# A change to a kernel

A Trainium2 kernel in Tile. Each change is traced through the code before it is run; then its result is given, and at the end why.

## The inputs

From the reference program:

~~~python
D_MODEL = 1024
BATCH = 1
SEQ = 1024
DEPTH = 1
GRID_W = 64
N_MEM = 256
HEAD_DIM = 64
NA_HEADS = 6
NA_WIDTH = NA_HEADS * HEAD_DIM
NA_WIN_ROWS = 8
NA_WIN_COLS = 16
RW_HEADS = 6
RW_WIDTH = RW_HEADS * HEAD_DIM
DECAY_LORA = 64
AAA_LORA = 64
GATE_LORA = 128
MEM_HEADS = 4
MEM_WIDTH = MEM_HEADS * HEAD_DIM
N_BRANCH = 3
N_EXPERTS = 16
EC_CAPACITY = 2
EXPERT_FF = 2 * D_MODEL
RMS_EPS = 1e-6
GN_EPS = 64e-5
IN_WIDTHS = (NA_WIDTH, NA_WIDTH, NA_WIDTH, RW_WIDTH, RW_WIDTH, RW_WIDTH, DECAY_LORA, AAA_LORA, GATE_LORA, MEM_WIDTH, D_MODEL, D_MODEL, D_MODEL)
D_IN = sum(IN_WIDTHS)
kernel_name = 'hybrid_na_rwkv7_mem_ecmoe_encoder'
~~~

The reference program's inputs, by name, type and shape:

~~~text
x: float32 [1, 1024, 1024]
mem: float32 [1, 256, 1024]
norm_mix_g: float32 [1, 1024]
norm_mem_g: float32 [1, 1024]
w_in: float32 [1, 1024, 5888]
na_rpb: float32 [1, 6, 15, 31]
rw_mu_rkv: float32 [1, 2, 3, 384]
rw_mu_w: float32 [1, 2, 64]
rw_mu_a: float32 [1, 2, 64]
rw_w0: float32 [1, 2, 384]
rw_w2: float32 [1, 2, 64, 384]
rw_a0: float32 [1, 2, 384]
rw_a2: float32 [1, 2, 64, 384]
rw_k_k: float32 [1, 384]
rw_k_a: float32 [1, 384]
rw_r_k: float32 [1, 6, 64]
rw_g2: float32 [1, 128, 384]
rw_ln_g: float32 [1, 384]
rw_ln_b: float32 [1, 384]
w_mem_kv: float32 [1, 1024, 512]
w_branch_na: float32 [1, 384, 1024]
w_branch_rw: float32 [1, 384, 1024]
w_branch_mem: float32 [1, 256, 1024]
w_out: float32 [1, 1024, 1024]
norm_ffn_g: float32 [1, 1024]
w_router: float32 [1, 1024, 16]
w_exp_gate: float32 [1, 16, 1024, 2048]
w_exp_up: float32 [1, 16, 1024, 2048]
w_exp_down: float32 [1, 16, 2048, 1024]
norm_final_g: float32 [1024]
~~~

## The kernel

This version passes the check below. Parts that the changes do not touch are left out, as marked.

~~~python
import math
from contextlib import ExitStack
import numpy as np
import concourse.bass as bass
import concourse.tile as tile
from concourse import mybir
from concourse._compat import with_exitstack
import concourse._compat as _compat
def _warn_once_fixed(msg, *args, **kwargs):
    kwargs.pop("level", None)
_compat.warn_once_per_call_stack = _warn_once_fixed
_compat.log.warn_once_per_call_stack = _warn_once_fixed
# ... lines 13 to 19 left out
I32 = mybir.dt.int32
U32 = mybir.dt.uint32
AF = mybir.ActivationFunctionType
OP = mybir.AluOpType
AX = mybir.AxisListType
PSUM = bass.MemoryType.PSUM
DRAM = bass.MemoryType.DRAM
S = 1024
D = 1024
NM = 256
NE = 16
CAP = 128
FF = 2048
KD = 8
NCH = 2
NT = NCH * 64
NSTEP = S // NT
NB = 12 * NCH
CEXP = math.exp(-0.5)
NEG = -1.0e30
RAWB, SPLB = 14, 4
DGE = 8192
# ... lines 42 to 52 stand in the diff
def shape_constants():
    p = np.arange(128)
    f = np.arange(128)
    ph, fh = p // 64, f // 64
    pt, ft = p % 64, f % 64
    same = ph[:, None] == fh[None, :]
    c = {}
    c["ident"] = (p[:, None] == f[None, :])
    c["cent"] = (p[:, None] == f[None, :]) - same / 64.0
    c["ones128"] = same
    t = np.arange(64)
    strict = t[None, :] > pt[:, None]
    incl = t[None, :] >= pt[:, None]
    c["mscore"] = np.concatenate([strict, incl], 1)
    own = ph[:, None, None] == np.arange(2)[None, :, None]
    c["ownin"] = (own & incl[:, None]).reshape(128, 128)
    c["hsel"] = ph[:, None] == np.arange(2)[None, :]
    e = np.zeros((128, 8, 32))
    for i in range(4):
        for q in range(8):
            e[NB * i:NB * i + NB, q, 4 * q + i] = 1.0
    c["eye32"] = e.reshape(128, 256)
    cols, at = [], {}
    n = 0
    for k_, v in c.items():
        v = np.asarray(v, np.float32)
        at[k_] = (n, n + v.shape[1])
        n += v.shape[1]
        cols.append(v)
    return np.ascontiguousarray(np.concatenate(cols, 1)), at
_CARR, _CAT = shape_constants()
_SCAN = np.ones((128, S // 64, 65), np.float32)
_SCAN[:, :, 0] = 0.0
NL = S // 64 * 65
_PAR = {}
def lay(inputs):
    a = {k: np.asarray(v) for k, v in inputs.items()}
    cm = lambda v: np.ascontiguousarray(v.reshape(-1, v.shape[-1] // 128, 128).transpose(2, 0, 1).reshape(128, -1))
    o = {}
    o["x"] = a["x"][0]
    o["mem"] = a["mem"][0]
    w = a["w_in"][0]
    cut = np.cumsum([0, 384, 384, 384, 384, 384, 384, 64, 64, 128, 256, 1024, 1024, 1024])
    s = lambda i: w[:, cut[i]:cut[i + 1]]
    wt = np.concatenate([s(6), s(7), s(8), s(3), s(4), s(5), s(0), s(1), s(2), s(9), s(10), s(11), s(12)], 1)
    tiles = lambda m: np.ascontiguousarray(m.reshape(m.shape[0] // 128, 128, m.shape[1] // 128, 128).transpose(2, 1, 0, 3))
    o["wt"] = tiles(wt)
# ... lines 100 to 106 stand in the diff
           ("rk", cm(a["rw_r_k"].reshape(1, 384))), ("lng", cm(a["rw_ln_g"])), ("lnb", cm(a["rw_ln_b"])),
           ("gffn", cm(a["norm_ffn_g"]))]
    n = 0
    for k, v in par:
        _PAR[k] = (n, n + v.shape[1])
        n += v.shape[1]
    o["par"] = np.ascontiguousarray(np.concatenate([v for _, v in par], 1))
    o["lora"] = np.ascontiguousarray(np.concatenate([a["rw_w2"][0], a["rw_a2"][0]], 1).transpose(1, 0, 2))
    o["g2"] = a["rw_g2"][0]
    o["gmix"], o["gmem"], o["gffn"], o["gfin"] = a["norm_mix_g"], a["norm_mem_g"], a["norm_ffn_g"], a["norm_final_g"][None]
    o["wr"] = np.ascontiguousarray(a["w_router"][0].reshape(8, 128, 16).transpose(1, 0, 2))
    for n, m in (("wg", "w_exp_gate"), ("wu", "w_exp_up")):
        o[n] = a[m][0].reshape(NE, 2, 4, 128, 4, 512).transpose(0, 4, 1, 3, 2, 5)
# ... lines 120 to 135 stand in the diff
    ir = np.clip(kr[None] - r[:, None] + 7, 0, 14)
    ic = np.clip(kc[None] - c[:, None] + 15, 0, 30)
# ... lines 138 to 144 stand in the diff
    dbg = dbg or {}
    V, A, G, PE, SP = nc.vector, nc.scalar, nc.gpsimd, nc.tensor, nc.sync
    LO, UP = slice(0, 64), slice(64, 128)
    dram = ctx.enter_context(tc.tile_pool(name="dram", bufs=1, space=DRAM))
    def scratch(name, shape):
        if name in dbg:
            return dbg[name]
        t = dram.tile(list(shape), F32, name=name)
        return t
    cp = ctx.enter_context(tc.tile_pool(name="cp", bufs=1))
    cst = cp.tile([128, _CARR.shape[1]], F32, name="cst")
    par = cp.tile([128, T["par"].shape[1]], F32, name="par")
    def C(n):
        return cst[:, _CAT[n][0]:_CAT[n][1]]
    def P_(n, i):
        return par[:, _PAR[n][0] + i:_PAR[n][0] + i + 1]
    ident = C("ident")
    mhalf = cp.tile([128, 16], F32, name="mhalf")
    V.memset(mhalf, -0.5)
    def row_b(name, pool):
        t = pool.tile([128, D], F32, name="grow")
        src = T[name]
        A.dma_start(t, bass.AP(tensor=src.tensor, offset=src.offset, ap=[[0, 128], [1, D]]))
        return t
    pz = [scratch(f"pz{d}", (15, 128, S)) for d in range(2)]
    pl = [scratch(f"pl{d}", (3, 128, NL)) for d in range(2)]
    plat = scratch("plat", (1, 128, S))
    pna = scratch("pna", (9, 128, S))
    pmq = scratch("pmq", (2, 128, S))
    pgt = scratch("pgt", (24, 128, S))
    pkv = scratch("pkv", (4, 128, NM))
    bon = [scratch(f"bon{d}", (3, 128, S)) for d in range(2)]
    yrw = [scratch(f"yrw{d}", (3, 128, S)) for d in range(2)]
    acc = scratch("acc", (S, D))
    h2d = scratch("h2d", (S, D))
    def rinv_of(ss, dst, n, inv_n, eps):
        t = cp.tile([128, 16], F32, name="rinv_t", bufs=2)
        V.tensor_scalar(t[:, :n], ss, inv_n, eps, op0=OP.mult, op1=OP.add)
        G.tensor_tensor(dst, t[:, :n], mhalf[:, :n], op=OP.pow)
    def newton(y, x, t):
        V.tensor_scalar(y.bitcast(I32), x.bitcast(I32), 1, None, op0=OP.logical_shift_right)
        V.tensor_scalar(y.bitcast(I32), y.bitcast(I32), -1, 0x5f3759df, op0=OP.mult, op1=OP.add)
        for _ in range(3):
            V.tensor_mul(t, y, y)
            V.scalar_tensor_tensor(t, t, -0.5, x, op0=OP.mult, op1=OP.mult)
            V.scalar_tensor_tensor(y, t, 1.5, y, op0=OP.add, op1=OP.mult)
    def split(pool, raw, shape, name, bufs, eng=None):
        hi = pool.tile(shape, F32R, name=name + "h", bufs=bufs)
        lo = pool.tile(shape, F32R, name=name + "l", bufs=bufs)
        split_to(hi, lo, raw, eng)
        return hi, lo
    def split_to(hi, lo, src, eng=None):
        if eng:
            eng.tensor_copy(hi, src)
        else:
            A.activation(hi, src, AF.Copy)
        V.tensor_sub(lo, src, hi.bitcast(F32))
    def mm3(out_, k_, K, lh, ll, rh, rl):
        PE.matmul(out_, lh, rh, start=(k_ == 0), stop=False)
        PE.matmul(out_, ll, rh, start=False, stop=False)
        PE.matmul(out_, lh, rl, start=False, stop=(k_ == K - 1))
# ... lines 206 to 211 left out
    def norm_T(pool, tps, src, ntile, grow, hi, lo):
        for i in range(ntile):
            with tc.high_priority(PRI):
                xt = pool.tile([128, D], F32, name="xt", bufs=XTB)
                SP.dma_start(xt, src[i * 128:(i + 1) * 128, :])
            sq = pool.tile([128, D], F32, name="sq", bufs=1)
            ss = pool.tile([128, 2], F32, name="ss", bufs=2)
            A.activation(sq, xt, AF.Square, accum_out=ss[:, 0:1])
# ... lines 220 to 222 left out
            for b in range(2):
                p = tps.tile([128, 512], F32, name="tr", bufs=5)
                for k in range(4):
                    PE.transpose(p[:, k * 128:(k + 1) * 128], h[:, (4 * b + k) * 128:(4 * b + k + 1) * 128], ident)
                split_to(hi[:, 4 * b:4 * b + 4, i * 128:(i + 1) * 128], lo[:, 4 * b:4 * b + 4, i * 128:(i + 1) * 128],
                         p.rearrange("p (k t) -> p k t", k=4))
    def project(rawp, w, j0, j1, rh, rl, n, func, scale, dst):
        for j in range(j0, j1):
            with tc.high_priority(100):
                raw = rawp.tile([128, KD, 128], F32, name="wraw", bufs=3)
                SP.dma_start(raw, w[j])
                wh, wl = split(pp, raw, [128, KD, 128], "w", 2)
            for s0 in range(0, n, 512):
                m = min(512, n)
                p = pbank()
                for k in range(KD):
                    mm3(p[:, :m], k, KD, wh[:, k], wl[:, k], rh[:, k, s0:s0 + m], rl[:, k, s0:s0 + m])
                with tc.high_priority():
                    po = pp.tile([128, 512], F32, name="po", bufs=2)
                    A.activation(po[:, :m], p[:, :m], func, scale=scale)
                SP.dma_start(dst[j - j0][:, s0:s0 + m], po[:, :m])
    hhi = pp.tile([128, KD, S], F32R, name="hhi")
    hlo = pp.tile([128, KD, S], F32R, name="hlo")
    with tc.tile_pool(name="wp", bufs=1, side="right", reuse_waits="tile") as wp:
        with (tc.tile_pool(name="np", bufs=1, side="right", reuse_waits="tile") as npool,
              tc.tile_pool(name="tps", bufs=1, space=PSUM, reuse_waits="tile") as tps):
            mhi = npool.tile([128, KD, NM], F32R, name="mhi")
            mlo = npool.tile([128, KD, NM], F32R, name="mlo")
            gm = npool.tile([128, D], F32, name="gm")
            gx = npool.tile([128, D], F32, name="gx")
            for t, nm in ((gm, "gmem"), (gx, "gmix")):
                A.dma_start(t, bass.AP(tensor=T[nm].tensor, offset=T[nm].offset, ap=[[0, 128], [1, D]]))
                if nm == "gmem":
                    A.dma_start(cst, T["cst"])
                    A.dma_start(par, T["par"])
            norm_T(npool, tps, T["mem"], 2, gm, mhi, mlo)
            norm_T(npool, tps, T["x"], 8, gx, hhi, hlo)
            project(wp, T["wkv"], 0, 4, mhi, mlo, NM, AF.Copy, 1.0, pkv)
        with (tc.tile_pool(name="qp", bufs=1, side="right", reuse_waits="tile") as qp,
              tc.tile_pool(name="qps", bufs=1, space=PSUM, reuse_waits="tile") as qps):
# ... lines 263 to 267 left out
            V.tensor_scalar(hka[:, 3:6], kas, -0.5, 1.0, op0=OP.mult, op1=OP.add)
            omu = qp.tile([128, 18], F32, name="omu")
            V.tensor_scalar(omu, par[:, _PAR["mu"][0]:_PAR["mu"][1]], -1.0, 1.0, op0=OP.mult, op1=OP.add)
            omw = qp.tile([128, 2], F32, name="omw")
            V.tensor_scalar(omw, par[:, _PAR["muwa"][0]:_PAR["muwa"][1]], -1.0, 1.0, op0=OP.mult, op1=OP.add)
# ... lines 273 to 275 left out
            for j in range(3):
                V.tensor_scalar(bork[:, j], C("ones128"), P_("rk", j), None, op0=OP.mult)
            lora = qp.tile([128, 2, 384], F32, name="lora")
            A.dma_start(lora, T["lora"])
            scan = qp.tile([128, NL], F32, name="scan")
            A.dma_start(scan, T["scan"])
# ... lines 282 to 284 left out
            def row(n, name, bufs):
                with tc.high_priority():
                    raw = wp.tile([128, KD, 128], F32, name="wraw", bufs=3)
                    SP.dma_start(raw, T["wt"][n])
                    wh, wl = split(pp, raw, [128, KD, 128], "w", 2)
                pf = qp.tile([128, S + 2], F32, name=name, bufs=bufs)
                G.memset(pf[:, 0:S + 2:S + 1], 0.0)
                for s0 in (0, 512):
                    p = pbank()
                    for k in range(KD):
                        mm3(p, k, KD, wh[:, k], wl[:, k], hhi[:, k, s0:s0 + 512], hlo[:, k, s0:s0 + 512])
                    with tc.high_priority():
                        A.activation(pf[:, 1 + s0:513 + s0], p, AF.Copy)
# ... lines 298 to 318 left out
            for j in range(3):
# ... lines 320 to 332 left out
                for d in range(2):
# ... lines 334 to 340 left out
                    rb = qp.tile([128, 8, 2, 64], F32, name="rb", bufs=1)
# ... lines 342 to 379 left out
    rp = rctx.enter_context(tc.tile_pool(name="rp", bufs=1, side="right", reuse_waits="tile"))
# ... lines 381 to 383 left out
        return rps.tile([128, 3, 128], F32, name="tr", bufs=2)
# ... lines 385 to 388 left out
    V.tensor_scalar(nsel, C("hsel"), -1.0, None, op0=OP.mult)
# ... lines 390 to 411 left out
    def load_unit(u):
# ... lines 413 to 416 left out
        pt = rp.tile([128, 12, NT], F32, name="pt", bufs=2)
        SP.dma_start(pt, pz[d][0:12, :, t0:t0 + NT].rearrange("j p t -> p j t"))
        XV = rp.tile([128, 3, NCH, 64], F32, name="XV", bufs=NU + 1)
# ... lines 420 to 423 left out
    def prep(u):
        ld, pt, XV = raw_in.pop(u)
# ... lines 426 to 439 left out
                V.scalar_tensor_tensor(fl(AR[:, :, :, 1, h]), fl(ch(R)), C("hsel")[:, h:h + 1], fl(E[:, :, :, 1:65]), op0=OP.mult, op1=OP.mult)
# ... lines 441 to 510 left out
    def chain(u):
# ... lines 512 to 519 left out
        def keys(c):
            pt = one()
# ... lines 522 to 530 left out
            A.activation(g[UP, :, :, 0, :], pv[UP, :, None, 0:64].to_broadcast([64, 3, 2, 64]), AF.Copy)
            A.activation(g[LO, :, :, 1, :], pv[LO, :, None, 0:64].to_broadcast([64, 3, 2, 64]), AF.Copy)
            bks[c] = bk
        def decay(c):
            sp = rp.tile([128, 3, 64], F32, name="sp", bufs=2)
            for h, q in enumerate((LO, UP)):
                V.tensor_mul(sp[q], gs[c][q, :, 0, h, :], pc[q, :, c].to_broadcast([64, 3, 64]))
            return sp
        keys(0)
        for h in range(2):
            q = slice(64 * h, 64 * h + 32)
            A.activation(LoT[q, :, :, h, 32:64], LT[q, :, :, 32:64], AF.Copy)
        yield
        for c in range(NCH):
            g = gs[c]
            gn = newG()
            gs.append(gn)
            u0 = chb()
            for j in range(3):
                for h, q in enumerate((LO, UP)):
                    PE.matmul(u0[q, j], AR[:, j, c, 0, h, :], g[:, j, 0, h, :], start=True, stop=True)
            u0s = rp.tile([128, 3, 64], F32, name="u0s", bufs=2)
            A.activation(u0s, u0, AF.Copy)
            sp = decay(c)
            yield
            u1 = chb()
            tb = lambda j: Tb[:, c, j].rearrange("p h t -> p (h t)")
            for j in range(3):
                PE.matmul(u1[:, j], tb(j), u0s[:, j], start=(j == 0), stop=False, skip_group_check=True)
            u1s = rp.tile([128, 3, 64], F32, name="u0s", bufs=2)
            A.activation(u1s, u1, AF.Copy)
            yield
            w = chb()
            for j in range(3):
                PE.matmul(w[:, j], LoT[:, c, j].rearrange("p h t -> p (h t)"), u1s[:, j], start=True, stop=True)
            ws = rp.tile([128, 3, 64], F32, name="u0s", bufs=2)
            A.activation(ws, w, AF.Copy)
            yield
            for j in range(3):
                PE.matmul(u1[:, j], tb(j), ws[:, j], start=False, stop=(j == 2), skip_group_check=True)
            V.tensor_copy(g[LO, :, 1, 0, :], u1[LO])
            A.activation(g[UP, :, 1, 1, :], u1[UP], AF.Copy)
            if c + 1 < NCH:
                keys(c + 1)
            yield
            sn = chb()
            for j in range(3):
                for h, q in enumerate((LO, UP)):
                    PE.matmul(sn[q, j], bks[c][:, j, 64 * h:64 * h + 64], g[:, j, 1, h, :], start=True, stop=True)
            for j in range(3):
                for h, q in enumerate((LO, UP)):
                    V.scalar_tensor_tensor(gn[q, j, 0, h, :], sn[q, j], pc[q, j, c], sp[q, j], op0=OP.mult, op1=OP.add)
            y = chb()
            for j in range(3):
                for h, q in enumerate((LO, UP)):
                    PE.matmul(y[q, j], g[:, j, 0, h, :], AR[:, j, c, 1, h, :], start=(j == 0), stop=False, skip_group_check=True)
            for j in range(3):
                for h, q in enumerate((LO, UP)):
                    PE.matmul(y[q, j], g[:, j, 1, h, :], LBs[c][:, j, h, :], start=False, stop=(j == 2), skip_group_check=True)
            if d == 0:
                dst = ysb[:, :, c * 64:c * 64 + 64]
            else:
                e = NT - 1 - c * 64
                dst = ysb[:, :, e:(e - 64 if e >= 64 else None):-1]
            A.activation(dst, y, AF.Copy)
            yield
        Gst[d] = gs[NCH]
        SP.dma_start(yrw[d][:, :, ta:ta + NT].rearrange("j p t -> p j t"), ysb)
        yield
    def fill_gen():
        jobs = []
        for j0, j1, fn, sc_, dst in ((11, 14, AF.Copy, 0.125, pna[0:3]), (14, 20, AF.Copy, 1.0, pna[3:9]),
                                     (20, 22, AF.Copy, 0.125, pmq), (22, 46, AF.Tanh, 0.5, pgt)):
            jobs += [(j, fn, sc_, dst[j - j0]) for j in range(j0, j1)]
        jobs = jobs[:NFILL]
        raws, ops = {}, {}
        def load(n):
            if n < len(jobs):
                raws[n] = pp.tile([128, KD, 128], F32, name="wraw", bufs=1)
                SP.dma_start(raws[n], T["wt"][jobs[n][0]])
        def prepw(n):
            if n < len(jobs):
                ops[n] = split(pp, raws.pop(n), [128, KD, 128], "w", 2)
        pend = []
        def evac():
            while pend:
                p, n, s0 = pend.pop()
                _, fn, sc_, dst = jobs[n]
                po = pp.tile([128, 512], F32, name="po", bufs=2)
                A.activation(po, p, fn, scale=sc_)
                SP.dma_start(dst[:, s0:s0 + 512], po)
# ... lines 622 to 624 left out
        for n in range(len(jobs)):
            wh, wl = ops.pop(n)
            for s0 in (0, 512):
                p = pbank()
                for k in range(KD):
                    for i, (l, r) in enumerate(((wh, hhi), (wl, hhi), (wh, hlo))):
                        PE.matmul(p, l[:, k], r[:, k, s0:s0 + 512], start=(k == 0 and i == 0), stop=(k == KD - 1 and i == 2))
# ... lines 632 to 636 left out
                        yield
                pend.append((p, n, s0))
        evac()
        while True:
            yield
# ... lines 642 to 644 left out
    with tc.manual_schedule():
        fill = fill_gen()
        tail = 0
        next(fill)
        load_unit(0)
        for _ in range(PRE):
            next(fill)
        rows = done = PRE
        for k in range(-2, len(units)):
            gens = []
            if k >= 0:
                gens.append(chain(k))
            if 0 <= k + 1 < len(units):
                gens.append(t_inverse(k + 1))
            if k + 2 < len(units):
                gens.append(prep(k + 2))
            while gens:
                gens = [g for g in gens if next(g, 0) is None]
                rows += (ROW0 if k < 0 else PER_ROW) if k < len(units) - 2 else (NFILL * 48 - RES - tail) / 28
                tail = done if k < len(units) - 2 else tail
                while done < rows:
                    next(fill)
                    done += 1
        for _ in range(NFILL * 48 + 1 - done):
            next(fill)
    rctx.close()
    rps_ctx.close()
    pre_ctx.close()
    pctx.close()
    yctx = ExitStack()
    aps_ctx = ExitStack()
    aps = aps_ctx.enter_context(tc.tile_pool(name="aps", bufs=1, space=PSUM, reuse_waits="tile"))
    ap = yctx.enter_context(tc.tile_pool(name="ap_", bufs=1, side="right", reuse_waits="tile"))
    mqx = ExitStack()
    mp = mqx.enter_context(tc.tile_pool(name="mq", bufs=1, reuse_waits="tile"))
    yh = mp.tile([128, KD, S], F32R, name="yh")
    yl = mp.tile([128, KD, S], F32R, name="yl")
# ... lines 682 to 688 stand in the diff
        lg = gq.tile([128, S], F32, name="lg")
        SP.dma_start(lg, plat[0])
        its = [(t0, j) for t0 in (0, 512) for j in range(3)]
        ld = {}
        def load(n):
            if n < len(its):
                t0, j = its[n]
                ld[n] = []
                for nm, src in (("y0", yrw[0]), ("y1", yrw[1]), ("b0", bon[0]), ("b1", bon[1])):
                    t = gq.tile([128, 512], F32, name=nm, bufs=2)
                    SP.dma_start(t, src[j][:, t0:t0 + 512])
                    ld[n].append(t)
        load(0)
        yield
        for n, (t0, j) in enumerate(its):
            load(n + 1)
            y0, y1, b0, b1 = ld.pop(n)
            G.tensor_tensor(y0, y0, y1, op=OP.add)
            G.tensor_tensor(b0, b0, b1, op=OP.add)
            if n == 0:
                A.activation(lg, lg, AF.Tanh, scale=0.5)
                G.tensor_scalar(lg, lg, 0.5, 0.5, op0=OP.mult, op1=OP.add)
            yield
            yield
            pcb = abank("gn")
            PE.matmul(pcb, C("cent"), y0, start=True, stop=True)
            A.activation(y1, pcb, AF.Copy)
            A.activation(b1, pcb, AF.Square)
            yield
            pn = abank("gn")
            for i in range(4):
                PE.matmul(pn[:, 2 * i:2 * i + 2], b1[:, i * 128:(i + 1) * 128], C("hsel"), start=True, stop=True)
            rn = gq.tile([128, 8], F32, name="grn", bufs=2)
            rinv_of(pn[:, 0:8], rn, 8, 1.0 / 64, 64e-5)
            rb = gq.tile([128, 8, 64], F32, name="grb", bufs=1)
            yield
            yield
            A.activation(rb, rn[:, :, None].to_broadcast([128, 8, 64]), AF.Copy)
            yield
            pb = abank("gn")
            for i in range(4):
                PE.transpose(pb[:, i * 128:(i + 1) * 128], rb[:, 2 * i:2 * i + 2].rearrange("p h t -> p (h t)"), ident)
            V.tensor_mul(y1, y1, pb)
            yield
            A.activation(y1, y1, AF.Identity, bias=P_("lnb", j), scale=P_("lng", j))
            G.tensor_tensor(y1, y1, b0, op=OP.add)
            pg = abank("gn")
            PE.matmul(pg, g2[:, j * 128:(j + 1) * 128], lg[:, t0:t0 + 512], start=True, stop=True)
            yield
            V.tensor_mul(y1, pg, y1)
            yield
# ... lines 740 to 824 stand in the diff
        vms.append(ap.tile([128, 4, 4, 128], F32, name="VT", bufs=2)[:, 0].rearrange("p (m a) t -> p m (a t)", m=2))
        SP.dma_start(kv, pkv.rearrange("j p t -> p j t"))
# ... lines 827 to 895 stand in the diff
                f, a, b = items[n]
                live[n] = f(a, b)
# ... lines 898 to 906 stand in the diff
                pass
        gqx.close()
    aps_ctx.close()
    yctx.close()
    wbp = mqx.enter_context(tc.tile_pool(name="wbp", bufs=1, reuse_waits="tile"))
    def wbr(dt_):
        with tc.high_priority():
            raw = wbp.tile([128, KD, 128], F32, name="wraw", bufs=2)
            SP.dma_start(raw, T["wbr"][dt_])
            if dt_ >= WB0:
                return split(wbp, raw, [128, KD, 128], "w", 2)
        w = [wbp.tile([128, KD, 128], F32R, name=f"w{v}", bufs=2) for v in "hl"]
        for k in range(0, KD, WBK):
            split_to(*(v[:, k:k + WBK] for v in w), raw[:, k:k + WBK])
        return w
    mctx = ExitStack()
    mps = mctx.enter_context(tc.tile_pool(name="mps", bufs=1, space=PSUM, reuse_waits="tile"))
    rawp = ctx.enter_context(tc.tile_pool(name="rawp", bufs=1, side="right", reuse_waits="tile"))
    wo0 = [[rawp.tile([128, 4, 512], F32R, name=f"raw{2 * v + b}") for b in range(2)] for v in range(2)]
    gs = [[[rawp.tile([128, 4, 512], F32R, name=f"raw{4 + 4 * t + 2 * v + b}") for b in range(2)] for v in range(2)]
          for t in range(2)]
    def mbank(tag="acc", bufs=4):
        return mps.tile([128, 512], F32, name=tag, bufs=bufs)
    def wout_half(n, stage, hs, k0=0, k1=KD):
        for k in range(k0, k1, 2):
            raw = stage.tile([128, KD, 128], F32, name="wraw", bufs=2).rearrange("p (k j) c -> p k (j c)", k=2)
            SP.dma_start(raw, T["wout"][n][:, k:k + 2])
            split_to(*(h[k // 4][:, k % 4:k % 4 + 2] for h in hs), raw)
        return hs
    with tc.tile_pool(name="mt", bufs=1, side="right", reuse_waits="tile") as mt:
        wq = [None, None]
        for dt_ in range(KD):
            wh, wl = wbr(dt_)
            for t0 in range(0, S, 512):
                gt = mt.tile([128, 3, 512], F32, name="gt", bufs=2)
                with tc.high_priority():
                    SP.dma_start(gt, pgt.rearrange("(b d) p t -> d p b t", b=3)[dt_][:, :, t0:t0 + 512])
                m = mt.tile([128, 512], F32, name="m", bufs=1)
                for b, (k0, n) in enumerate(((0, 3), (6, 2), (3, 3))):
                    gb = (0, 2, 1)[b]
                    p = mbank()
                    for k in range(n):
                        mm3(p, k, n, wh[:, k0 + k], wl[:, k0 + k], yh[:, k0 + k, t0:t0 + 512], yl[:, k0 + k, t0:t0 + 512])
                    if b == 0:
                        V.scalar_tensor_tensor(m, gt[:, gb], 1.0, p, op0=OP.add, op1=OP.mult)
                    else:
                        w = mt.tile([128, 512], F32, name="u", bufs=2)
                        V.scalar_tensor_tensor(w, gt[:, gb], 1.0, p, op0=OP.add, op1=OP.mult)
                        G.tensor_tensor(m, m, w, op=OP.add)
                gh, gl = (v[dt_ // 4][:, dt_ % 4] for v in gs[t0 // 512])
                A.activation(gh, m, AF.Copy, scale=0.5)
                V.scalar_tensor_tensor(gl, m, 0.5, gh.bitcast(F32),
                                       op0=OP.mult, op1=OP.subtract)
# ... lines 960 to 963 left out
    def rawt():
        n = nraw[0] % RAWB
        nraw[0] += 1
        return rest.pop(n, None) or (rawp if n < 12 else rawq).tile([128, 2048], F32, name=f"raw{n}")
    def fetch(n, e, f, b):
        raw = rawt()
        SP.dma_start(raw, T[n][e, f, b].rearrange("p a c -> p (a c)"))
        return raw
# ... lines 972 to 982 left out
    affT, affw = (aff[:PH, b * (S // 2):(b + 1) * (S // 2)] for b in range(2))
    G.memset(affT, 0.0)
    with tc.tile_pool(name="tp", bufs=1, reuse_waits="tile") as tp:
        grow = row_b("gffn", tp)
        wr = tp.tile([128, KD, NE], F32, name="wr")
        SP.dma_start(wr, T["wr"])
# ... lines 989 to 993 left out
        for i in range(8):
            SP.dma_start(x2[i], T["x"][i * 128:(i + 1) * 128, :])
        wq[1] = [[tp.tile([128, 4, 512], F32R, name=f"wo1{v}{b}") for b in range(2)] for v in "hl"]
        wrg = tp.tile([128, KD, NE], F32, name="wrg")
        V.tensor_tensor(wrg, wr, par[:, _PAR["gffn"][0]:_PAR["gffn"][1], None].to_broadcast([128, KD, NE]), op=OP.mult)
# ... lines 999 to 1001 left out
        def mm(s_, p, k0, k1):
            n, i = s_ // 8, s_ % 8
            for k in range(k0, k1):
                gh, gl = (v[k // 4][:, k % 4, i % 4 * 128:(i % 4 + 1) * 128] for v in gs[i // 4])
                mm3(p, k, KD, gh, gl,
                    wq[n][0][k // 4][:, k % 4], wq[n][1][k // 4][:, k % 4])
        def add(s_, p):
# ... lines 1009 to 1011 left out
            if n:
                SP.dma_start(acc[i * 128:(i + 1) * 128, :], x2[i])
        def transposed(s_):
            n, i = s_ // 8, s_ % 8
            p = mbank("tr", 2)
            for k in range(4):
                PE.transpose(p[:, k * 128:(k + 1) * 128], x2[i][:, n * 512 + k * 128:n * 512 + (k + 1) * 128], ident)
            hT = tp.tile([128, 4, 128], F32, name="hT", bufs=3)
            A.activation(hT.rearrange("p k t -> p (k t)"), p, AF.Copy)
            aft[s_] = hT
            sq = tp.tile([128, 512], F32, name="sq", bufs=2)
            A.activation(sq, x2[i][:, n * 512:(n + 1) * 512], AF.Square, accum_out=ss[:, i, n:n + 1])
            if n:
                G.tensor_tensor(ss[:, i, 0:1], ss[:, i, 0:1], ss[:, i, 1:2], op=OP.add)
                G.tensor_scalar(ss[:, i, 0:1], ss[:, i, 0:1], 1.0 / D, 1e-6, op0=OP.mult, op1=OP.add)
                G.tensor_tensor(ss[:, i, 2:3], ss[:, i, 0:1], mhalf[:, 0:1], op=OP.pow)
        def logits(s_):
            n, i = s_ // 8, s_ % 8
            hT = aft.pop(s_)
            for k in range(4):
                PE.matmul(pl[:, i], hT[:, k], wrg[:, 4 * n + k], start=(s_ == 0 and k == 0), stop=(s_ == 15 and k == 3),
                          skip_group_check=True)
            if n:
                st = tp.tile([128, 4], F32, name="st", bufs=2)
                af = tp.tile([128, NE], F32, name="af", bufs=2)
                V.tensor_reduce(st[:, 0:1], pl[:, i], axis=AX.X, op=OP.max)
                V.tensor_scalar(st[:, 1:2], st[:, 0:1], ss[:, i, 2:3], -1.0, op0=OP.mult, op1=OP.mult)
                A.activation(af, pl[:, i], AF.Exp, bias=st[:, 1:2], scale=ss[:, i, 2:3], accum_out=st[:, 2:3])
                aft[i] = af, st
        def affinity(i):
            af, st = aft[i]
            V.reciprocal(st[:, 3:4], st[:, 2:3])
            V.tensor_scalar(af, af, st[:, 3:4], None, op0=OP.mult)
        def by_expert(i):
            pa = mps.tile([NE, 128], F32, name="pa", bufs=1)
            PE.transpose(pa, aft.pop(i)[0], ident)
            V.tensor_copy(affT[half[i // 4], i % 4 * 128:(i % 4 + 1) * 128], pa)
        def normalise(i):
# ... lines 1050 to 1053 left out
            else:
                A.activation(h, x2[i], AF.Copy, scale=ss[:, i, 2:3])
                G.tensor_tensor(h, h, grow, op=OP.mult)
                hs.append((i, h))
# ... lines 1058 to 1088 left out
    rawq = ctx.enter_context(tc.tile_pool(name="rawq", bufs=1, side="right", reuse_waits="tile"))
    rest.update((n, rawq.tile([128, 2048], F32, name=f"raw{n}")) for n in range(12, RAWB))
    epx = ExitStack()
    ep = epx.enter_context(tc.tile_pool(name="ep", bufs=1, reuse_waits="tile"))
# ... lines 1093 to 1097 left out
    def piece(n, e, f, b, eng=V):
        raw = first.pop((n, e, f, b), None) or fetch(n, e, f, b)
        hi = ep.tile([128, 2048], F32R, name="ewh", bufs=SPLB)
        lo = ep.tile([128, 2048], F32R, name="ewl", bufs=SPLB)
        A.activation(hi, raw, AF.Copy)
        eng.tensor_tensor(lo, raw, hi.bitcast(F32), op=OP.subtract)
# ... lines 1104 to 1108 left out
        V.max(out=tv[:, 8 * r:8 * r + 8], in_=a)
        if r + 1 < CAP // 8:
            V.match_replace(out=b, in_to_replace=tv[:, 8 * r:8 * r + 8], in_values=a, imm_value=-1.0)
        V.max_index(out=ti[:, 8 * r:8 * r + 8], in_max=tv[:, 8 * r:8 * r + 8], in_values=a)
# ... lines 1113 to 1118 left out
    V.tensor_tensor(keep, lov, hiv, op=OP.is_ge)
    V.tensor_sub(loi, loi, hii)
    V.tensor_tensor(hiv, lov, hiv, op=OP.max)
# ... lines 1122 to 1142 left out
    for k_, (hi, lo) in early.items():
        his[k_], los[k_] = hi, lo
    ts = []
    with tc.tile_pool(name="eps", bufs=1, space=PSUM, reuse_waits="tile") as ps, tc.manual_schedule():
# ... lines 1147 to 1224 left out
        at = 0
        sg = py = None
        for s_ in range(steps + 1):
# ... lines 1228 to 1233 left out
            if s_:
                pt = bank("tr", 2)
# ... lines 1236 to 1300 left out
def kernel(**inputs):
# ... lines 1302 to 1306 left out
    arrays, T = {}, {}
    for name, a in lay({k: inputs[k] for k in _NAMES}).items():
        arrays[f"in_{name}_dram"] = a
        T[name] = nc.dram_tensor(f"in_{name}_dram", a.shape, _mybir.dt.from_np(a.dtype), kind="ExternalInput").ap()
# ... lines 1311 to 1315 left out
~~~

## The check

Each version is built for the chip and then run in the instruction-level simulator with its race detector on. The run must end, and the outputs must be finite and agree with the reference within bounds. A version can fail by a data race, a semaphore race, a deadlock, NaN or inf, wrong values, a read of memory that it has not written, or a refusal by the build. The simulator fills memory that was never written with NaN and refuses most reads of bytes that still belong to an earlier tile. Tile gives a tile its slot at its first write; tiles of one tag take their slots in the order in which the code first writes them, while other ready work may be reordered; a deadlock over slots is found when the kernel is built. The race detector takes semaphore waits and drains, with what follows from them, as order. Queue order serves between TensorE's matmuls and transposes, except in the row-tile case below; on another engine it does not order a compute instruction's write after an earlier compute instruction's read, whatever the distance. It also counts as data races, when nothing orders them, two engines on one PSUM bank and 32-partition quadrant, reads included; two matmuls from different row tiles of one tiling mode into one bank and quadrant; and two Pool instructions in which different Q7 cores both read or both write the same 16 partitions, the cores being counted from each operand's start partition. A wait on an engine's compute instruction covers its earlier compute instructions. Most reads of SBUF or PSUM bytes last written under another tensor's name are refused, padding included.

## Change 1, to the kernel above

~~~diff
--- before.py
+++ after.py
@@ -42,11 +42,11 @@
 LAG = (9, 9, 9, 3, 3, 3, 2, 2, 1)
 WOS = (3, 4, 5, 6)
 NRV = 5
-GN0 = 5
+GN0 = 2
 SCB = 1
 WB0, WBK = 2, 4
-PIPE = (("hi", 6), ("exp", 1), ("recip", 2), ("lo", 6), ("mul", 2), ("score", 0), ("trans", 3), ("mix", 5))
-NB_ = dict(s=2, tr=2, gn=2, av=2)
+PIPE = (("out", 4), ("exp", 1), ("recip", 2), ("score", 0), ("trans", 2), ("mix", 3))
+NB_ = dict(s=2, tr=2, gn=1, av=1)
 PSEQ = "E A | B X | x0 | r0 | s0 o0 x1 | r1 | s1 o1 L | | T"
 PRI, XTB = None, 3
 NFILL, PER_ROW, TROW, PFB, RES, PRE, ROW0 = 35, 7.0, 8, 2, 24, 26, 10
@@ -100,7 +100,7 @@
     o["wkv"] = tiles(a["w_mem_kv"][0])
     o["wbr"] = tiles(np.concatenate([a["w_branch_na"][0], a["w_branch_rw"][0], a["w_branch_mem"][0]], 0))
     o["wout"] = np.ascontiguousarray(a["w_out"][0].reshape(8, 128, 2, 512).transpose(2, 1, 0, 3))
-    o["rpb"] = np.concatenate([window_bias(a["na_rpb"][0], rt, ct) for rt in range(3) for ct in range(3)], 2)
+    o["rpb"] = np.stack([np.concatenate([window_bias(a["na_rpb"][0], rh, ct) for ct in range(3)], 3) for rh in range(2)], 1)
     par = [("mu", cm(a["rw_mu_rkv"][0].reshape(6, 384))),
            ("muwa", np.concatenate([a["rw_mu_w"][0], a["rw_mu_a"][0]], 1).T),
            ("w0", cm(a["rw_w0"][0])), ("a0", cm(a["rw_a0"][0])), ("kk", cm(a["rw_k_k"])), ("ka", cm(a["rw_k_a"])),
@@ -120,16 +120,13 @@
     o["wd"] = a["w_exp_down"][0].reshape(NE, 4, 2, 2, 128, D).transpose(0, 1, 2, 4, 3, 5)
     o["cst"], o["scan"] = _CARR, _SCAN.reshape(128, NL)
     return {k: np.ascontiguousarray(v) for k, v in o.items()}
-NROW, NCOL = (8, 12, 8), (24, 32, 24)
-ROW0S, COL0S = (0, 0, 4, 8), (0, 8, 24, 40)
-RTYPE, CTYPE = (0, 1, 1, 2), (0, 1, 1, 2)
-BOFF = np.cumsum([0] + [r * c for r in NROW for c in NCOL])
-NBIAS = int(BOFF[-1])
+NROW, NCOL, COL0S, CTYPE = 12, (24, 32, 24), (0, 8, 24, 40), (0, 1, 1, 2)
+BOFF = [0, 288, 672, 960]
 WSUM = sum(NCOL[t] for t in CTYPE)
-def window_bias(rpb, rt, ct):
-    rg, cg = (0, 1, 3)[rt], (0, 1, 3)[ct]
-    r, c = 4 * rg + np.arange(4), 16 * cg + np.arange(16)
-    kr, kc = ROW0S[rg] + np.arange(NROW[rt]), COL0S[cg] + np.arange(NCOL[ct])
+def window_bias(rpb, rh, ct):
+    cg = (0, 1, 3)[ct]
+    r, c = 8 * rh + np.arange(8), 16 * cg + np.arange(16)
+    kr, kc = 4 * rh + np.arange(NROW), COL0S[cg] + np.arange(NCOL[ct])
     r0, c0 = np.clip(r - 4, 0, 8), np.clip(c - 8, 0, 48)
     rows, cols = (kr[None] >= r0[:, None]) & (kr[None] < r0[:, None] + 8), (kc[None] >= c0[:, None]) & (kc[None] < c0[:, None] + 16)
     inside = rows[:, None, :, None] & cols[None, :, None, :]
@@ -138,7 +135,7 @@
     t = rpb[:, ir[:, None, :, None], ic[None, :, None, :]]
     out = np.full(t.shape, NEG, np.float32)
     out[:, inside] = t[:, inside]
-    return np.ascontiguousarray(out.reshape(3, 128, -1).transpose(1, 0, 2))
+    return out.reshape(3, 2, 128, -1).transpose(0, 2, 1, 3)
 @with_exitstack
 def block_kernel(ctx: ExitStack, tc: tile.TileContext, T, out, dbg=None, upto=99):
     nc = tc.nc
@@ -682,7 +679,7 @@
     gqx = ExitStack()
     gq = gqx.enter_context(tc.tile_pool(name="gnp", bufs=1, reuse_waits="tile"))
     def abank(tag):
-        return aps.tile([128, 512], F32, name=tag, bufs=NB_[tag])
+        return aps.tile([128, 2, 512] if tag == "s" else [128, 512], F32, name=tag, bufs=NB_[tag])
     def group_norm():
         g2 = gq.tile([128, 384], F32, name="g2")
         SP.dma_start(g2, T["g2"])
@@ -740,85 +737,118 @@
             hi = yh[:, 3 + j, t0:t0 + 512]
             A.activation(hi, y1, AF.Copy)
             G.tensor_tensor(yl[:, 3 + j, t0:t0 + 512], y1, hi.bitcast(F32), op=OP.subtract)
-    na = {}
+    na, bias = {}, {}
+    grid = lambda t: t.rearrange("p (r c) -> p r c", c=64)
+    def bias_load(m):
+        if m < 6:
+            bias[m] = ap.tile([128, 2, BOFF[3]], F32, name="bias", bufs=3)
+            SP.dma_start(bias[m], T["rpb"][m // 2, m % 2])
     def na_load(j):
-        bias = ap.tile([128, NBIAS], F32, name="bias", bufs=2)
         q = ap.tile([128, S], F32, name="q", bufs=2)
         kt = ap.tile([128, S], F32, name="kt", bufs=1)
         VC = ap.tile([128, 16 * WSUM], F32, name="VC", bufs=1)
-        for t, src in ((kt, pna[3 + j]), (q, pna[j]), (bias, T["rpb"][:, j])):
-            SP.dma_start(t, src)
+        SP.dma_start(kt, pna[3 + j])
+        SP.dma_start(q, pna[j])
+        if j == 0:
+            bias_load(0)
         VW = []
         for c0, ct in zip(COL0S, CTYPE):
             at, w = sum(v.shape[1] for v in VW), NCOL[ct]
             VW.append(VC[:, at:at + 16 * w])
-            SP.dma_start(VW[-1].rearrange("p (r c) -> p r c", c=w), pna[6 + j].rearrange("p (r c) -> p r c", c=64)[:, :, c0:c0 + w])
+            SP.dma_start(VW[-1].rearrange("p (r c) -> p r c", c=w), grid(pna[6 + j])[:, :, c0:c0 + w])
         VT = ap.tile([128, 4, 4, 128], F32, name="VT", bufs=2)
-        qb = [ap.tile([128, 4, 4, 2, 64], F32R, name=f"qb{v}", bufs=2) for v in "hl"]
+        qb = [ap.tile([128, 2, 4, 128], F32R, name=f"qb{v}", bufs=2) for v in "hl"]
         KT = [ap.tile([128, S], F32R, name=f"KT{v}", bufs=2) for v in "hl"]
-        na[j] = bias, KT, qb, VT
+        na[j] = KT, qb, VT
+        yield
         yield
         for v in (slice(0, 512), slice(512, 1024)):
             A.activation(KT[0][:, v], kt[:, v], AF.Copy)
-            G.tensor_tensor(KT[1][:, v], kt[:, v], KT[0][:, v].bitcast(F32), op=OP.subtract)
-            yield
-        for cg in range(4):
-            qg = q.rearrange("p (g r c) -> p g r c", g=4, r=4)[:, :, :, 16 * cg:16 * cg + 16]
-            for h in range(2):
-                hi, lo = (v[:, cg, :, h].rearrange("p g (r c) -> p g r c", r=4) for v in qb)
-                V.tensor_scalar(hi, qg, C("hsel")[:, h:h + 1], None, op0=OP.mult)
-                V.scalar_tensor_tensor(lo, qg, C("hsel")[:, h:h + 1], hi.bitcast(F32), op0=OP.mult, op1=OP.subtract)
-                if cg % 2 or not h:
-                    yield
+            (G if j else V).tensor_tensor(KT[1][:, v], kt[:, v], KT[0][:, v].bitcast(F32), op=OP.subtract)
+            yield
+        for rh in range(2):
+            hi, lo = (v[:, rh].rearrange("p g (r c) -> p g r c", c=16) for v in qb)
+            src = q[:, 512 * rh:512 * rh + 512].rearrange("p (r g c) -> p g r c", r=8, g=4)
+            A.activation(hi, src, AF.Copy)
+            (G if j else V).tensor_tensor(lo, src, hi.bitcast(F32), op=OP.subtract)
+            yield
         for cg in range(4):
             p = abank("tr")
             w = NCOL[CTYPE[cg]]
             for i in range(4):
                 PE.transpose(p[:4 * w, i * 128:(i + 1) * 128], VW[cg][:, 4 * i * w:4 * (i + 1) * w], ident)
-            A.activation(VT[:4 * w, cg], p[:4 * w].rearrange("p (i c) -> p i c", i=4), AF.Copy)
-            yield
-    def na_item(j, g):
-        bias, KT, qb, VT = na[j]
-        rg, cg = g // 4, g % 4
-        w, nc4 = NCOL[CTYPE[cg]], NROW[RTYPE[rg]] // 4
-        r0, c0 = ROW0S[rg], COL0S[cg]
-        n = 4 * nc4 * w
-        b0 = int(BOFF[3 * RTYPE[rg] + CTYPE[cg]])
-        tokens = lambda y: y[:, j].rearrange("p (r c) -> p r c", c=64)[:, 4 * rg:4 * rg + 4, 16 * cg:16 * cg + 16]
+            src, dst = p[:4 * w].rearrange("p (i c) -> p i c", i=4), VT[:4 * w, cg]
+            if cg % 2:
+                V.tensor_copy(dst, src)
+            else:
+                A.activation(dst, src, AF.Copy)
+            if cg % 2:
+                yield
+    def attention(score_of, trans_of, mix_of, tokens):
         o = {}
         def score():
-            s = abank("s")
-            mm3(s[:, :n], 0, 1, *(v[:, cg, rg].rearrange("p h t -> p (h t)") for v in qb),
-                *(v.rearrange("p (r c) -> p r c", c=64)[:, r0:r0 + 4 * nc4, c0:c0 + w] for v in KT))
-            o["sb"] = sb = ap.tile([128, 512], F32, name="sb", bufs=4)[:, :n]
-            o["st"] = st = ap.tile([128, 8], F32, name="st", bufs=4)
-            V.tensor_tensor_reduce(out=sb, in0=s[:, :n], in1=bias[:, b0:b0 + n],
-                                   scale=1.0, scalar=-3.0e38, op0=OP.add, op1=OP.max, accum_out=st[:, 0:1])
-            V.tensor_scalar(st[:, 1:2], st[:, 0:1], -1.0, None, op0=OP.mult)
+            o["st"] = ap.tile([128, 8], F32, name="st", bufs=4)
+            score_of(o)
         def exp():
-            A.activation(o["sb"], o["sb"], AF.Exp, bias=o["st"][:, 1:2], scale=1.0, accum_out=o["st"][:, 2:3])
+            for h in range(2):
+                A.activation(o["sb"][h], o["e"][h], AF.Exp, bias=o["st"][:, 2 + h:3 + h], scale=1.0, accum_out=o["st"][:, 4 + h:5 + h])
         def recip():
-            V.reciprocal(o["st"][:, 3:4], o["st"][:, 2:3])
-        def mul():
-            V.tensor_scalar(o["sb"], o["sb"], o["st"][:, 3:4], None, op0=OP.mult)
+            V.reciprocal(o["st"][:, 6:8], o["st"][:, 4:6])
+            o["rb"] = rb = ap.tile([128, 2, 64], F32, name="rb", bufs=2)
+            G.tensor_copy(rb, o["st"][:, 6:8, None].to_broadcast([128, 2, 64]))
         def trans():
-            p = abank("tr")
-            for k in range(nc4):
-                PE.transpose(p[:4 * w, k * 128:(k + 1) * 128], o["sb"][:, k * 4 * w:(k + 1) * 4 * w], ident)
-            o["pt"] = pt = ap.tile([128, 512], F32, name="pt", bufs=3)
-            A.activation(pt[:4 * w, :128 * nc4], p[:4 * w, :128 * nc4], AF.Copy)
+            trans_of(o)
         def mix():
             o["av"] = av = abank("av")
-            for k in range(nc4):
+            mix_of(o, av)
+            PE.transpose(av[:, 128:256], o["rb"].rearrange("p h c -> p (h c)"), ident)
+            A.activation(o["rb"].rearrange("p h c -> p (h c)"), av[:, 128:256], AF.Copy)
+        def out():
+            y = ap.tile([128, 128], F32, name="y", bufs=3)
+            V.tensor_mul(y, o["av"][:, 0:128], o["rb"].rearrange("p h c -> p (h c)"))
+            y = tokens(y)
+            A.activation(tokens(yh), y, AF.Copy)
+            G.tensor_tensor(tokens(yl), y, tokens(yh).bitcast(F32), op=OP.subtract)
+        return locals()
+    def na_item(j, g):
+        KT, qb, VT = na[j]
+        rh, cg = g // 4, g % 4
+        w = NCOL[CTYPE[cg]]
+        r0, c0 = 4 * rh, COL0S[cg]
+        n, m = NROW * w, 4 * w
+        b0 = BOFF[CTYPE[cg]]
+        def tokens(y):
+            if y.ndim == 2:
+                return y.rearrange("p (r c) -> p r c", c=16)
+            return grid(y[:, j])[:, 8 * rh:8 * rh + 8, 16 * cg:16 * cg + 16]
+        def score(o):
+            s, st = abank("s"), o["st"]
+            for i, (a, b) in enumerate(((0, 0), (1, 0), (0, 1))):
                 for h, q in enumerate((LO, UP)):
-                    PE.matmul(av[q, 0:64], VT[:4 * w, cg, r0 // 4 + k, 64 * h:64 * h + 64],
-                              o["pt"][:4 * w, k * 128 + 64 * h:k * 128 + 64 * h + 64], start=(k == 0), stop=(k == nc4 - 1))
-        def hi():
-            A.activation(tokens(yh), o["av"][:, 0:64].rearrange("p (r c) -> p r c", c=16), AF.Copy)
-        def lo():
-            V.tensor_sub(tokens(yl), o["av"][:, 0:64].rearrange("p (r c) -> p r c", c=16), tokens(yh).bitcast(F32))
-        return locals()
-    kb = [ap.tile([128, 2, 2, NM], F32R, name=f"kb{v}") for v in "hl"]
+                    PE.matmul(s[:, h, :n], qb[a][q, rh, cg], grid(KT[b][q])[:, r0:r0 + NROW, c0:c0 + w], start=(i == 0), stop=(i == 2))
+            sb = ap.tile([128, 2, 384], F32, name="sb", bufs=4)
+            o["e"] = o["sb"] = [sb[:, h, :n] for h in range(2)]
+            for h in range(2):
+                V.tensor_tensor_reduce(out=sb[:, h, :n], in0=s[:, h, :n], in1=bias[2 * j + rh][:, h, b0:b0 + n],
+                                       scale=1.0, scalar=-3.0e38, op0=OP.add, op1=OP.max, accum_out=st[:, h:h + 1])
+            V.tensor_scalar(st[:, 2:4], st[:, 0:2], -1.0, None, op0=OP.mult)
+        def trans(o):
+            o["pt"] = pt = ap.tile([128, 2, 384], F32, name="pt", bufs=3)
+            for h in range(2):
+                p = abank("tr")
+                for k in range(3):
+                    PE.transpose(p[:m, k * 128:(k + 1) * 128], o["sb"][h][:, k * m:(k + 1) * m], ident)
+                if h:
+                    V.tensor_copy(pt[:m, h], p[:m, :384])
+                else:
+                    A.activation(pt[:m, h], p[:m, :384], AF.Copy)
+        def mix(o, av):
+            for k in range(3):
+                for h, q in enumerate((LO, UP)):
+                    PE.matmul(av[q, 0:128], VT[:m, cg, rh + k, 64 * h:64 * h + 64], o["pt"][:m, h, k * 128:(k + 1) * 128],
+                              start=(k == 0), stop=(k == 2))
+        return attention(score, trans, mix, tokens)
+    kb = [ap.tile([128, 2, NM], F32R, name=f"kb{v}") for v in "hl"]
     qm, vms = [], []
     def mem_load():
         kv = ap.tile([128, S], F32, name="kt", bufs=1).rearrange("p (j m) -> p j m", j=4)
@@ -827,69 +857,60 @@
         raw = [ap.tile([128, S], F32, name="q", bufs=2) for _ in range(2)]
         for j in range(2):
             SP.dma_start(raw[j], pmq[j])
-        qm.extend(ap.tile([128, 2, S], F32R, name=f"qb{v}", bufs=2) for v in "hl")
+            qm.append([ap.tile([128, 2, 4, 128], F32R, name=f"qb{v}", bufs=2).rearrange("p a g t -> p (a g t)") for v in "hl"])
         yield
-        for h in range(2):
-            V.tensor_scalar(kb[0][:, :, h], kv[:, 0:2], C("hsel")[:, h:h + 1], None, op0=OP.mult)
-            yield
-            V.scalar_tensor_tensor(kb[1][:, :, h], kv[:, 0:2], C("hsel")[:, h:h + 1], kb[0][:, :, h].bitcast(F32), op0=OP.mult, op1=OP.subtract)
-            yield
+        yield
+        A.activation(kb[0], kv[:, 0:2], AF.Copy)
+        G.tensor_tensor(kb[1], kv[:, 0:2], kb[0].bitcast(F32), op=OP.subtract)
+        yield
         for j in range(2):
             for v in (slice(0, 512), slice(512, 1024)):
-                A.activation(qm[0][:, j, v], raw[j][:, v], AF.Copy)
-                G.tensor_tensor(qm[1][:, j, v], raw[j][:, v], qm[0][:, j, v].bitcast(F32), op=OP.subtract)
-                yield
+                A.activation(qm[j][0][:, v], raw[j][:, v], AF.Copy)
+                G.tensor_tensor(qm[j][1][:, v], raw[j][:, v], qm[j][0][:, v].bitcast(F32), op=OP.subtract)
+                if j == 0 or v.start:
+                    yield
         for m in range(2):
             p = abank("tr")
             for j in range(2):
                 PE.transpose(p[:, j * 128:(j + 1) * 128], kv[:, 2 + j, m * 128:(m + 1) * 128], ident)
-            A.activation(vms[0][:, m], p[:, :256], AF.Copy)
+            V.tensor_copy(vms[0][:, m], p[:, :256])
             yield
     def mem_item(j, i):
         ts = slice(i * 128, (i + 1) * 128)
-        o = {}
-        def score():
-            o["s"] = s = abank("s")
-            mm3(s, 0, 1, *(v[:, j, ts] for v in qm), *(v[:, j].rearrange("p h m -> p (h m)") for v in kb))
-            o["st"] = st = ap.tile([128, 8], F32, name="st", bufs=4)
-            V.tensor_reduce(st[:, 0:2], s.rearrange("p (h m) -> p h m", h=2), axis=AX.X, op=OP.max)
+        def tokens(y):
+            return y if y.ndim == 2 else y[:, 6 + j, ts]
+        def score(o):
+            s, st = abank("s"), o["st"]
+            for i_, (a, b) in enumerate(((0, 0), (1, 0), (0, 1))):
+                for h, q in enumerate((LO, UP)):
+                    PE.matmul(s[:, h, :NM], qm[j][a][q, ts], kb[b][q, j], start=(i_ == 0), stop=(i_ == 2))
+            V.tensor_reduce(st[:, 0:2], s[:, :, :NM], axis=AX.X, op=OP.max)
             V.tensor_scalar(st[:, 2:4], st[:, 0:2], -1.0, None, op0=OP.mult)
-            o["sb"] = ap.tile([128, 2, 256], F32, name="sb", bufs=4)
-        def exp():
-            for h in range(2):
-                A.activation(o["sb"][:, h], o["s"][:, h * 256:(h + 1) * 256], AF.Exp, bias=o["st"][:, 2 + h:3 + h], scale=1.0,
-                             accum_out=o["st"][:, 4 + h:5 + h])
-        def recip():
-            V.reciprocal(o["st"][:, 6:8], o["st"][:, 4:6])
-        def mul():
-            for h in range(2):
-                V.tensor_scalar(o["sb"][:, h], o["sb"][:, h], o["st"][:, 6 + h:7 + h], None, op0=OP.mult)
-        def trans():
+            sb = ap.tile([128, 2, 384], F32, name="sb", bufs=4)
+            o["e"], o["sb"] = ([t[:, h, :NM] for h in range(2)] for t in (s, sb))
+        def trans(o):
+            o["pt"] = pt = ap.tile([128, 2, 384], F32, name="pt", bufs=3)
             p = abank("tr")
             for h in range(2):
                 for m in range(2):
-                    PE.transpose(p[:, (2 * h + m) * 128:(2 * h + m + 1) * 128], o["sb"][:, h, m * 128:(m + 1) * 128], ident)
-            o["pt"] = ap.tile([128, 512], F32, name="pt", bufs=3)
-            A.activation(o["pt"], p, AF.Copy)
-        def mix():
-            o["av"] = av = abank("av")
-            for h, q in enumerate((LO, UP)):
-                for m in range(2):
+                    PE.transpose(p[:, (2 * h + m) * 128:(2 * h + m + 1) * 128], o["sb"][h][:, m * 128:(m + 1) * 128], ident)
+            V.tensor_copy(pt[:, :, :NM], p.rearrange("p (h m) -> p h m", h=2))
+        def mix(o, av):
+            for m in range(2):
+                for h, q in enumerate((LO, UP)):
                     PE.matmul(av[q, 0:128], vms[0][:, m, (2 * j + h) * 64:(2 * j + h + 1) * 64],
-                              o["pt"][:, (2 * h + m) * 128:(2 * h + m + 1) * 128], start=(m == 0), stop=(m == 1))
-        def hi():
-            A.activation(yh[:, 6 + j, ts], o["av"][:, 0:128], AF.Copy)
-        def lo():
-            V.tensor_sub(yl[:, 6 + j, ts], o["av"][:, 0:128], yh[:, 6 + j, ts].bitcast(F32))
-        return locals()
+                              o["pt"][:, h, m * 128:(m + 1) * 128], start=(m == 0), stop=(m == 1))
+        return attention(score, trans, mix, tokens)
     with tc.manual_schedule():
         for _ in na_load(0):
             pass
-        items = [(na_item, j, r) for j in range(3) for r in range(16)] + [(mem_item, j, i) for j in range(2) for i in range(8)]
-        side = {1: na_load(1), 17: na_load(2), 33: mem_load()}
+        for m in (1, 2):
+            bias_load(m)
+        items = [(na_item, j, g) for j in range(3) for g in range(8)] + [(mem_item, j, i) for j in range(2) for i in range(8)]
+        side = {0: na_load(1), 8: na_load(2), 16: mem_load()}
         gn = group_norm()
         live, extra = {}, []
-        for n in range(len(items) + 6):
+        for n in range(len(items) + 5):
             if n in side:
                 extra.append(side[n])
             if n < len(items):
@@ -898,9 +919,12 @@
             for part, lag in PIPE:
                 if n - lag in live:
                     live[n - lag][part]()
-            live.pop(n - 6, None)
+            live.pop(n - 4, None)
+            if n in (3, 7, 11):
+                bias_load(n // 4 + 3)
             extra = [g for g in extra if next(g, 0) is None]
             if n >= GN0:
+                next(gn, 0)
                 next(gn, 0)
         for g in extra + [gn]:
             for _ in g:
~~~

### Trace

1. The diff, in order.
 - Constants: `GN0` 5→2. `PIPE` is now out 4, exp 1, recip 2, score 0, trans 2, mix 3. `NB_` is s 2, tr 2, gn 1, av 1.
 - `rpb` becomes a stack over (pair, rh); `window_bias` covers 8 query rows and 12 key rows.
 - `abank("s")` becomes `[128, 2, 512]`.
 - `na_load`: bias moves to `bias_load` (tag bias, 3 slots); `qb` becomes `[128, 2, 4, 128]` without head masks.
 - `attention` is shared by `na_item` and `mem_item`; new tags `rb` and `y`; scores use K=64 row tiles.
 - `mem_load`: two pairs of tag `qb` tiles, unmasked `kb`, fewer yields.
 - Driver: 24 + 16 items, loads at n = 0, 8, 16, bias loads at n = 3, 7, 11, `gn` stepped twice per n.

2. PSUM space. s takes 2 slots × 2 banks = 4, tr 2, gn 1, av 1: 8 banks, which fits exactly. SBUF: `qb` falls from 32768 to 16384 bytes and `kb` from 8192 to 4096. `bias` grows from 17920 to 23040, `sb` from 8192 to 12288, `pt` from 6144 to 9216, and `rb` and `y` add 2560. The pool shrinks, so space closes.

3. Bias shape. `t` is (6, 8, 16, 12, w), reshaped to (3, 2, 128, 12w) and transposed to (3, 128, 2, 12w). Concatenation on axis 3 gives 288+384+288 = 960, and the stack on axis 1 gives `[j, rh]` of [128, 2, 960], matching the tile. Keys for rh=0 are rows 0..11, and queries 0..7 need rows up to 10. For rh=1 the keys are rows 4..15, and queries start at r0 = 4 to 8. Covered.

4. Row tiles. Do the LO and UP score matmuls share a bank? `PE.matmul(s[:, h, :n], qb[a][q, rh, cg], ...)`: h=0 lies in the first 2 KiB of each partition, h=1 in the second. The Trainium skill's PSUM page forbids two row tiles of one tiling mode writing one bank and quadrant at the same time; these use different banks. Closed by the 512-wide last dimension. In `mix`, LO and UP are column tiles in different quadrants, and the transpose into `av[:, 128:256]` starts after both groups stop.

5. Single-slot tags. At step n, `out` of item n-4 reads `av` before `mix` of n-3 writes the next one. In `group_norm` each of `pcb`, `pn`, `pb` has its reads written before the next `abank("gn")` is first written, and `pg` is read before the following `pcb`. `rb` has 2 slots: `out(n-4)` precedes `recip(n-2)`. These close.

6. Bias slots. Loads 0, 1, 2 come first. Load 3 at n=3 follows score(3), the last reader of bias 0; loads 4 and 5 follow score(7) and score(11). This closes.

7. Query layout. The destination is `"p g (r c) -> p g r c"`, [128, 4, 8, 16]; the source is `"p (r g c) -> p r g c"`, [128, 8, 4, 16]. Do they pair the same token? In iteration order both sides run through 512 contiguous elements, so `qb[rh]` would be plain raster: column group 0 would hold two full grid rows, not an 8×16 block. `tokens` and the bias assume the block. The counts match, 512 against 512. Unless a builder shape check stops it, the values would be wrong once the kernel runs; no printed line states such a check.

8. Slots of `qb`, bufs=2, in first-write order: na0, na1, na2, mem j=0, mem j=1. So mem j=0 replaces na1 and mem j=1 replaces na2. When is mem j=1 first written, and when is na2 last read?
 - na2 belongs to items 16 to 23. Its last read is score(23), issued at n=23.
 - `mem_load` enters at n=16. The calls at 16 and 17 stop at the first two yields, 18 does `kb`, 19 and 20 do the halves of j=0. Because of `if j == 0 or v.start: yield`, 21 does both halves of j=1.
 - So `A.activation(qm[1][0][:, v], ...)` stands at n=21, after that step's PIPE. It needs the slot that score(22) and score(23) still read.

9. Can the write simply wait while PE runs ahead to score(23)? The block is `tc.manual_schedule()`, so each engine is taken in written order. The Trainium skill's TensorE page says matmuls start and complete in program order, and its PSUM page makes the ScalarE queue strict FIFO.
 - `gn` is stepped after `extra`. Its calls at step n are 2(n-2)+1 and 2(n-2)+2; the first is the initial load, then nine yields per iteration.
 - At n=21 these are calls 39 and 40. Call 40 is the segment with `pcb` and `A.activation(b1, pcb, AF.Square)`, on ACT behind the blocked `qm[1]` write.
 - At n=22, call 41 is the `pn` segment: `PE.matmul(pn..., b1[...])`, which needs that `b1`.
 - score(23) follows on PE at n=23.

10. The cycle: the ACT write of `qm[1][0]` waits for PE score(23); score(23) stands behind the `pn` matmuls; those wait for ACT's `b1`; `b1` stands behind the write. A strictly program-ordered allocator is stuck even earlier, since na2's release depends on instructions not yet reached. Before the change only one `qm` pair existed, taking na1's slot, so no such wait was there.

11. Remaining places. The mem `VT` slot replaces na1, whose last mix is at n=18, before its write at n=22. Mem j=0's `qb` is written at n=19, after score(15). Raw `q` and `kt` tiles replace data consumed during `na_load(1)` and `na_load(2)`. `exp` reads mem scores from PSUM at lag 1 with two s slots, so these close.

12. Weighing. The slot cycle holds on every schedule that keeps written order and is found when the kernel is built, before the query permutation of step 7 could show as wrong values. A shape refusal at step 7 would come earlier, but rests on an unprinted check. The forecast is a deadlock over the `qb` slots.

Verdict before the run: it deadlocks (chance of passing: 3 in 100).

### Result

The version deadlocked.

~~~text
DeadlockException: Deadlock detected!
Tile qbh_9608 (needed by I-9871, InstActivation from kernel.py::868) is waiting for a slot of tag 'qbh' (without tag= or offset=, a tile's tag is its name) of pool 'ap_' (bufs=2); all of that tag's slots are held by qbh_9169, qbh_9605.
If the tiles on a line above must be live at the same time, raise bufs= for their tag or give some of them another tag.
  line 1336, in kernel: with _tile.TileContext(nc) as tc:
~~~

## Trying a fix

Steps 8 to 10 found it: `qbh_9608`, which ACT's I-9871 needs, is `qm[1][0]`; `qbh_9605` is `qm[0][0]`, and `qbh_9169` is na2's, still read by score(23). Writing `qm[1]` from n=24, after score(23), needs no third slot.

~~~diff
--- before.py
+++ after.py
@@ -868,12 +868,13 @@
                 A.activation(qm[j][0][:, v], raw[j][:, v], AF.Copy)
                 G.tensor_tensor(qm[j][1][:, v], raw[j][:, v], qm[j][0][:, v].bitcast(F32), op=OP.subtract)
-                if j == 0 or v.start:
+                yield
+            if j == 0:
+                for m in range(2):
+                    p = abank("tr")
+                    for i in range(2):
+                        PE.transpose(p[:, i * 128:(i + 1) * 128], kv[:, 2 + i, m * 128:(m + 1) * 128], ident)
+                    V.tensor_copy(vms[0][:, m], p[:, :256])
                     yield
-        for m in range(2):
-            p = abank("tr")
-            for j in range(2):
-                PE.transpose(p[:, j * 128:(j + 1) * 128], kv[:, 2 + j, m * 128:(m + 1) * 128], ident)
-            V.tensor_copy(vms[0][:, m], p[:, :256])
-            yield
+                yield
     def mem_item(j, i):
         ts = slice(i * 128, (i + 1) * 128)
~~~

The value transposes move to n=21 and 22, after mix(15) at n=18 has read the na1 `VT` slot; `qm[1]` is written at n=24 and 25, before its first score at n=32. No slot or byte is added, and every reused slot has its last reader written earlier. The remaining risk is a second fault that the deadlock hid, such as a race in the new row tiles or wrong values. Chance of passing: 80 in 100.

The patched version passed the check.

The pass confirms that the slot wait is gone and that no second fault stood behind it for the check; the patched version was not run on a chip. The patch cures the fault for the check. It adds no slot and keeps the change whole; it gives up only the early split of memory pair 1, at n=21, and moves the value transposes up one step. Pair 0, written at 19 and 20, needed no mending.

## Why change 1 failed

The deciding rule is that a tile takes its slot at its first write, and that the build deadlocks when the slot can be freed only by a read that cannot be placed before that write. That first write is settled by the check's terms, and the message names the slot. That score(23) could not come first is inferred in steps 9 and 10, from each engine keeping its written order under `tc.manual_schedule()`. Before the change the single `qm` pair took na1's slot, whose readers were all written before `mem_load` entered at n=33; the second pair brought in the slot that na2 still held.

On a chip. The build stops while the instructions are being ordered, so no program exists and nothing reaches a chip.

The trace in hindsight. The first verdict, a deadlock over the `qb` slots, was right. Step 8 decided it: "21 does both halves of j=1" against score(23) at n=23. Steps 9 and 10 recount correctly: `gn` calls 39 and 40 at n=21, 41 at n=22, with nine yields an iteration.

Step 7 missed in its forecast for the check. The patched version leaves both lines as they were, was not refused by the build, and its outputs agree with the reference within the bounds. Its reading of the views is not refuted: the destination runs over `p g r c` and the source over `p r g c`, as the printed lines show. The printed text does not explain why the outputs still stay within the bounds, so the pass does not prove that the query tokens are paired rightly. In step 12, the deadlock did come before any value could be compared, and the shape refusal did not occur.

To carry over. When a generator that refills a slot tag is interleaved under `tc.manual_schedule()`, place each tile's first write by loop step and by its place within the step, and see whether the last read of the tile whose slot it takes is written earlier, if only within the same step. Where that read is written later, look for a chain of waits and engine orders that leads from the read back to the write.
